# A change to a kernel

A Trainium2 kernel in raw Bass for eight cores. Each change is traced through the code before it is run; then its result is given, and at the end why.

## The inputs

From the reference program:

~~~python
D_MODEL = 1024
BATCH = 4
SEQ = 8192
DEPTH = 1
D_FF = 2816
D_CONV = D_MODEL // 2
D_POOL = D_MODEL - D_CONV
CONV_WIDTH = 31
POOL_WINDOWS = (2, 4, 8, 16)
N_POOL_GROUPS = len(POOL_WINDOWS)
POOL_GROUP = D_POOL // N_POOL_GROUPS
D_IN = 2 * D_CONV + D_POOL
RMS_EPS = 1e-6
LN_EPS = 1e-5
FFN_RES_WEIGHT = 0.5
def setup_inputs(seed: int = 0) -> dict:
    key = jax.random.key(seed)
    ks = jax.random.split(key, 24)
    f32 = jnp.float32
    def nrm(k, shape, fan_in):
        return jax.random.normal(k, shape, f32) * (fan_in ** -0.5)
    def gain(k, n):
        return 1.0 + 0.02 * jax.random.normal(k, (n,), f32)
    def bias(k, n):
        return 0.02 * jax.random.normal(k, (n,), f32)
    return {
        "x": jax.random.normal(ks[0], (BATCH, SEQ, D_MODEL), f32),
        "ffn1_norm": gain(ks[1], D_MODEL),
        "ffn1_w_gate": nrm(ks[2], (D_MODEL, D_FF), D_MODEL),
        "ffn1_w_up": nrm(ks[3], (D_MODEL, D_FF), D_MODEL),
        "ffn1_w_down": nrm(ks[4], (D_FF, D_MODEL), D_FF),
        "mix_norm": gain(ks[5], D_MODEL),
        "w_in": nrm(ks[6], (D_MODEL, D_IN), D_MODEL),
        "conv_dw": nrm(ks[7], (CONV_WIDTH, D_CONV), CONV_WIDTH),
        "conv_dw_b": bias(ks[8], D_CONV),
        "conv_ln_g": gain(ks[9], D_CONV),
        "conv_ln_b": bias(ks[10], D_CONV),
        "conv_pw": nrm(ks[11], (D_CONV, D_CONV), D_CONV),
        "pool_w": nrm(ks[12], (N_POOL_GROUPS, POOL_GROUP, POOL_GROUP), POOL_GROUP),
        "pool_scale": gain(ks[13], D_POOL),
        "w_out": nrm(ks[14], (D_CONV + D_POOL, D_MODEL), D_CONV + D_POOL),
        "ffn2_norm": gain(ks[15], D_MODEL),
        "ffn2_w_gate": nrm(ks[16], (D_MODEL, D_FF), D_MODEL),
        "ffn2_w_up": nrm(ks[17], (D_MODEL, D_FF), D_MODEL),
        "ffn2_w_down": nrm(ks[18], (D_FF, D_MODEL), D_FF),
        "final_norm": gain(ks[19], D_MODEL),
    }
~~~

## The kernel

This version passes the check below. Parts that the changes do not touch are left out, as marked.

~~~python
import numpy as np
import concourse.bass as bass
import concourse.mybir as mybir
from concourse.bass_utils import run_bass_kernel_spmd
F32 = mybir.dt.float32
BF16 = mybir.dt.bfloat16
AF = mybir.ActivationFunctionType
ALU = mybir.AluOpType
D_MODEL = 1024
D_FF = 2816
D_CONV = 512
CONV_W = 31
KC = 8
FCH = 11
CC = 4
HALO = 32
SUBW = 512
TT = 1024
NSLOT = 6
NBANK = 8
NBF = 4
NTMP = 3
NDG = 3
RMS_EPS = 1e-6
LN_EPS = 1e-5
V_FFN1, V_MIX, V_FFN2, V_FIN = 0, 8, 16, 24
V_NORM = (V_FFN1, V_MIX, V_FFN2, V_FIN)
V_CB, V_LNG, V_LNB, V_PSC = 32, 36, 40, 44
V_DW = 48
NV = V_DW + CC * CONV_W
A, B, H = 0, 1, 2
SUB_N = (SUBW, SUBW, HALO)
SUB_SL = (slice(HALO, HALO + SUBW), slice(HALO + SUBW, HALO + TT), slice(0, HALO))
NX = 3
NFIRST = 4
GROUPS = ((0, 4), (4, 4), (8, 3))
class Once:
    def __init__(self, eng):
        self.eng, self.got = eng, {}
    def wait_ge(self, s, v):
        if self.got.get(s.name, 0) < v:
            self.got[s.name] = v
            self.eng.wait_ge(s, v)
def schedule(nt):
    out = []
    early, late = [], []
    def flush(pending):
        out.extend(pending)
        pending.clear()
    def ffn(j, f, subs):
        for s in subs:
            for fc in range(8):
# ... lines 53 to 137 left out
    return out
def bank_table(steps):
    tab = {}
    turns = [0] * NBANK
    held = set()
    at = 0
    def give(lab, hold=False):
        nonlocal at
        while at in held:
            at = (at + 1) % NBANK
        tab[lab] = (at, turns[at])
        turns[at] += 1
        if hold:
            held.add(at)
        at = (at + 1) % NBANK
    for st in steps:
        kind = st[0]
# ... lines 155 to 170 left out
        elif kind in ("norm", "down", "p", "pw", "pool", "wo"):
            give(st)
    return tab
def weight_order(nt):
    out = []
    for j in range(nt):
# ... lines 177 to 198 left out
def build_program(nt=4):
    TOK = nt * TT
    nc = bass.Bass("TRN2", target_bir_lowering=False)
    def din(name, shape):
        return nc.dram_tensor(name, list(shape), F32, kind="ExternalInput").ap()
# ... lines 204 to 206 left out
    ident_d = din("ident", [128, 128])
    W = {}
# ... lines 209 to 213 left out
    W["conv_pw"] = din("conv_pw", [D_CONV, D_CONV])
    W["pool_w"] = din("pool_w", [4 * 128, 128])
    W["w_out"] = din("w_out", [D_MODEL, D_MODEL])
    outT_d = nc.dram_tensor("outT", [D_MODEL, TOK], F32, kind="ExternalOutput").ap()
    WCOLS = HALO + TT
    sb = nc.alloc_sbuf_tensor
    xbuf = [sb(f"x{i}_sb", [128, KC, SUBW], F32) for i in range(NX)]
    xhalo = sb("xh_sb", [128, KC, HALO], F32)
    hT = sb("hT_sb", [128, KC, WCOLS], BF16)
    actT = sb("actT_sb", [128, FCH, WCOLS], BF16)
    wring = [sb(f"wr{i}", [128, 8, 512], BF16) for i in range(NSLOT)]
    bfr = [sb(f"bfr{i}", [128, SUBW], BF16) for i in range(NBF)]
    tmpf = [sb(f"tmpf{i}", [128, SUBW], F32) for i in range(NTMP)]
    stt = [sb(f"stt{i}", [128, SUBW], F32) for i in range(2)]
    lnM = sb("lnM", [128, SUBW], F32)
    lnV = sb("lnV", [128, SUBW], F32)
    ubuf = [sb(f"ubuf{i}", [128, CC, HALO + SUBW], BF16) for i in range(2)]
    pbuf = [sb(f"pbuf{i}", [128, CC, 16 + SUBW], F32) for i in range(2)]
    psc = [sb(f"psc{i}", [128, 16 + SUBW], F32) for i in range(2)]
    flat = actT[:].rearrange("p k c -> p (k c)")
    convo = flat[:, 0:2 * CC * SUBW].bitcast(F32).rearrange("p (k c) -> p k c", k=CC)
    yb = flat[:, 2 * CC * SUBW:3 * CC * SUBW].rearrange("p (k c) -> p k c", k=CC)
    catT = flat[:, 3 * CC * SUBW:5 * CC * SUBW].rearrange("p (k c) -> p k c", k=2 * CC)
    mixed = [sb(f"mixed{i}", [128, SUBW], BF16) for i in range(2)]
    dgr = [sb(f"dgr{i}", [128, 8, 128], BF16) for i in range(NDG)]
    dgp = [sb(f"dgp{i}", [128, 8, 128], BF16) for i in range(NDG)]
    vecs = sb("vecs_sb", [128, NV], F32)
    wh = sb("wh_sb", [128, CC * CONV_W], F32)
    ones = sb("ones_sb", [128, 128], BF16)
    ident = sb("ident_sb", [128, 128], BF16)
    identf = sb("identf_sb", [128, 128], F32)
    epsc = sb("epsc_sb", [128, 2], F32)
    posb = sb("pos_sb", [128, 16], F32)
    rcnt = sb("rcnt_sb", [128, CC, 16], F32)
    fix = sb("fix_sb", [128, 16], F32)
    bank = [nc.alloc_psum_tensor(f"bank{i}", [128, SUBW], F32) for i in range(NBANK)]
    sem = nc.alloc_semaphore
    bank_full = [sem(f"bank_full{i}") for i in range(NBANK)]
    bank_free = [sem(f"bank_free{i}") for i in range(NBANK)]
    w_full = [sem(f"w_full{i}") for i in range(NSLOT)]
    w_first = [[sem(f"w_first{i}_{q}") for q in range(NFIRST)] for i in range(2)]
    x_in = [[sem(f"x_in{i}_{c}") for c in range(KC)] for i in range(NX)]
    xh_in = sem("xh_in")
    x_out = [[sem(f"x_out{i}_{c}") for c in range(KC)] for i in range(NX)]
    c_vecs, c_pos, c_ident = sem("c_vecs"), sem("c_pos"), sem("c_ident")
    const_ready = sem("const_ready")
    sq_done = sem("sq_done")
    sq_used = sem("sq_used")
    rstd_done = sem("rstd_done")
    h_done = sem("h_done")
    fin_done = sem("fin_done")
    dg_done = [sem("dgr_done"), sem("dgp_done")]
    dg_used = [sem("dgr_used"), sem("dgp_used")]
    hist_done = sem("hist_done")
    convo_done = sem("convo_done")
    lnmv_done = sem("lnmv_done")
    lnv_done = sem("lnv_done")
    lnr_done = sem("lnr_done")
    ln_t = sem("ln_t")
    y_done = sem("y_done")
    tree = sem("tree")
    mixed_done = sem("mixed_done")
    steps = schedule(nt)
    BANK = bank_table(steps)
    worder = weight_order(nt)
    WN = {w[0]: n for n, w in enumerate(worder)}
    norms = [st for st in steps if st[0] == "norm"]
    NORM = {st: i for i, st in enumerate(norms)}
    SQ = {}
    for st in steps:
        if st[0] in ("norm", "evac"):
            for c in range(8):
                SQ[st + (c,)] = len(SQ)
    sq_labels = list(SQ)
    SQ_USED = {}
    n_used = 0
    for lab in sq_labels:
        st, c = lab[:-1], lab[-1]
        if st[0] == "norm":
            closes = BANK[st] if c == 7 else None
        else:
            closes = BANK[(("s1", "s2")[c % 2],) + st[1:]] if c >= 6 else None
        if closes is None:
            n_used += 1
            SQ_USED[SQ[lab]] = (sq_used, n_used)
        else:
            SQ_USED[SQ[lab]] = (bank_full[closes[0]], closes[1] + 1)
    TMP = {}
    for st in steps:
        if st[0] in ("up", "ag"):
            TMP[st] = len(TMP)
        elif st[0] == "ln":
            for c in range(CC):
                TMP[st + (c,)] = len(TMP)
    tmp_labels = list(TMP)
    HN = {st: i for i, st in enumerate(st for st in norms if st[2] < 3)}
    FIN = {(st[1], st[3]): i for i, st in enumerate(st for st in norms if st[2] == 3)}
    LN = {(st[1], st[2]): i for i, st in enumerate(st for st in steps if st[0] == "ln")}
    HIST = {(st[1], st[2]): i for i, st in enumerate(st for st in steps if st[0] == "hist")}
    def full_of(lab):
        b, u = BANK[lab]
        return bank_full[b], u + 1
    def free_of(lab):
        b, u = BANK[lab]
        return bank_free[b], u + 1
    def tmp_free(k):
        lab = tmp_labels[k - NTMP]
        if lab[0] == "up":
            return free_of(("upm",) + lab[1:])
        if lab[0] == "ag":
            return free_of(("a",) + lab[1:])
        return y_done, LN[(lab[1], lab[2])] * CC + lab[3] + 1
    def h_label(j, n, s):
        return ("norm", j, n, s)
    def x_of(j, s):
        return xhalo if s == H else xbuf[(2 * j + s) % NX]
    def x_done(j, n, s, c):
        if n == 0:
            if s == H:
                return xh_in, 16
            return x_in[(2 * j + s) % NX][c], 16 * ((2 * j + s) // NX + 1)
        if n == 1:
            return free_of(("down", j, 0, s, 1, c))
        if n == 2:
            return free_of(("wo", j, s, c))
        return free_of(("down", j, 1, s, 1, c))
    def pe_program(t):
        need = Once(t)
        def open_bank(lab):
            b, u = BANK[lab]
            if u:
                need.wait_ge(bank_free[b], u)
            return bank[b], bank_full[b]
        def weights(key, fi=NFIRST - 1):
            n = WN[key]
            if n < 2:
                need.wait_ge(w_first[n][fi], 16)
            else:
                need.wait_ge(w_full[n % NSLOT], 16 * (n // NSLOT + (1 if n % NSLOT > 1 else 0)))
            return wring[n % NSLOT]
        need.wait_ge(const_ready, 4)
        dg_n = [0, 0]
        for st in steps:
            kind, j = st[0], st[1]
            if kind == "norm":
                n = SUB_N[st[3]]
                ps, full = open_bank(st)
                for c in range(KC):
                    q = SQ[st + (c,)]
                    need.wait_ge(sq_done, q + 1)
                    ins = t.matmul(ps[:, 0:n], lhsT=ones[:], rhs=bfr[q % NBF][:, 0:n], start=(c == 0), stop=(c == 7))
                    if c < 7:
                        ins.then_inc(sq_used, 1)
                    else:
                        ins.then_inc(full, 1)
            elif kind == "up":
                _, _, f, s, fc = st
                n, sl = SUB_N[s], SUB_SL[s]
                half, r = divmod(fc, FCH)
                g, fi = divmod(r, 4)
                for nm, key in (("gate", "g"), ("upm", "u")):
                    w = weights((key, j, f, half, g), fi)
                    ps, full = open_bank((nm,) + st[1:])
                    need.wait_ge(h_done, KC * (HN[h_label(j, 2 * f, s)] + 1))
                    for k in range(KC):
                        ins = t.matmul(ps[:, 0:n], lhsT=w[:, k, fi * 128:(fi + 1) * 128], rhs=hT[:, k, sl],
                                       start=(k == 0), stop=(k == KC - 1))
                    ins.then_inc(full, 1)
            elif kind == "down":
                _, _, f, s, half, dc = st
                n, sl = SUB_N[s], SUB_SL[s]
                dg, dl = divmod(dc, 4)
                w0 = weights(("d", j, f, half, dg, 0))
                w1 = weights(("d", j, f, half, dg, 1))
                ps, full = open_bank(st)
                need.wait_ge(*free_of(("upm", j, f, s, half * FCH + FCH - 1)))
                for fl in range(FCH):
                    w = w0 if fl < 8 else w1
                    ins = t.matmul(ps[:, 0:n], lhsT=w[:, fl % 8, dl * 128:(dl + 1) * 128], rhs=actT[:, fl, sl],
                                   start=(fl == 0), stop=(fl == FCH - 1))
                ins.then_inc(full, 1)
            elif kind == "ag":
                _, _, s, c = st
                n, sl = SUB_N[s], SUB_SL[s]
                for nm, key in (("a", "wa"), ("g", "wg")):
# ... lines 399 to 401 left out
                    for k in range(KC):
                        ins = t.matmul(ps[:, 0:n], lhsT=w[:, k, c * 128:(c + 1) * 128], rhs=hT[:, k, sl],
                                       start=(k == 0), stop=(k == KC - 1))
                    ins.then_inc(full, 1)
            elif kind == "p":
                _, _, s, c = st
# ... lines 408 to 410 left out
                for k in range(KC):
                    ins = t.matmul(ps[:, 0:n], lhsT=w[:, k, c * 128:(c + 1) * 128], rhs=hT[:, k, sl],
                                   start=(k == 0), stop=(k == KC - 1))
                ins.then_inc(full, 1)
            elif kind == "conv":
                _, _, s, c = st
# ... lines 417 to 426 left out
                for j0 in range(0, CONV_W, 8):
# ... lines 428 to 435 left out
                    if i < CONV_W - 1:
                        ins.then_inc(dg_used[own], 1)
                    else:
                        ins.then_inc(full, 1)
            elif kind == "evac":
                p1, full1 = open_bank(("s1",) + st[1:])
                p2, full2 = open_bank(("s2",) + st[1:])
                for c in range(2 * CC):
                    q = SQ[st + (c,)]
                    ps, full = (p1, full1) if c % 2 == 0 else (p2, full2)
                    need.wait_ge(sq_done, q + 1)
                    ins = t.matmul(ps[:], lhsT=ones[:], rhs=bfr[q % NBF][:], start=(c < 2), stop=(c >= 6))
                    if c < 6:
                        ins.then_inc(sq_used, 1)
                    else:
                        ins.then_inc(full, 1)
            elif kind == "pw":
                _, _, s, co = st
                w = weights(("pw", j))
                ps, full = open_bank(st)
                need.wait_ge(y_done, CC * (LN[(j, s)] + 1))
                for k in range(CC):
                    ins = t.matmul(ps[:], lhsT=w[:, k, co * 128:(co + 1) * 128], rhs=yb[:, k, :],
                                   start=(k == 0), stop=(k == CC - 1))
                ins.then_inc(full, 1)
            elif kind == "pool":
                _, _, s, g = st
                m = (2 * j + s) * CC + g
                w = weights(("pl", j))
                ps, full = open_bank(st)
                need.wait_ge(mixed_done, m + 1)
                t.matmul(ps[:], lhsT=w[:, g, 0:128], rhs=mixed[m % 2][:], start=True, stop=True).then_inc(full, 1)
            elif kind == "wo":
                _, _, s, dc = st
                w = weights(("wo", j, dc // 4))
                dl = dc % 4
                ps, full = open_bank(st)
                for co in range(CC):
                    need.wait_ge(*free_of(("pw", j, s, co)))
                for g in range(CC):
                    need.wait_ge(*free_of(("pool", j, s, g)))
                for k in range(2 * CC):
                    ins = t.matmul(ps[:], lhsT=w[:, k, dl * 128:(dl + 1) * 128], rhs=catT[:, k, :],
                                   start=(k == 0), stop=(k == 2 * CC - 1))
                ins.then_inc(full, 1)
    def act_program(a):
        need = Once(a)
        need.wait_ge(const_ready, 4)
        need.wait_ge(c_vecs, 16)
        for st in steps:
            kind, j = st[0], st[1]
            if kind == "norm":
                _, _, nn, s = st
                n, sl, i = SUB_N[s], SUB_SL[s], NORM[st]
                for c in range(KC):
                    q = SQ[st + (c,)]
                    need.wait_ge(*x_done(j, nn, s, c))
                    if q >= NBF:
                        need.wait_ge(*SQ_USED[q - NBF])
                    a.activation(out=bfr[q % NBF][:, 0:n], in_=x_of(j, s)[:, c, :], func=AF.Square).then_inc(sq_done, 1)
                need.wait_ge(*full_of(st))
                if i >= 2:
                    old = norms[i - 2]
                    if old[2] < 3:
                        need.wait_ge(h_done, KC * (HN[old] + 1))
                    else:
                        need.wait_ge(fin_done, KC * (FIN[(old[1], old[3])] + 1))
                b = BANK[st][0]
                r = stt[i % 2]
                a.activation(out=r[:, 0:n], in_=bank[b][:, 0:n], func=AF.Ln, scale=1.0 / D_MODEL,
                             bias=epsc[:, 0:1]).then_inc(bank_free[b], 1)
                need.wait_ge(*free_of(st))
                a.activation(out=r[:, 0:n], in_=r[:, 0:n], func=AF.Exp, scale=-0.5).then_inc(rstd_done, 1)
            elif kind == "up":
                n, k = SUB_N[st[3]], TMP[st]
                lab = ("gate",) + st[1:]
                b = BANK[lab][0]
                need.wait_ge(*full_of(lab))
                if k >= NTMP:
                    need.wait_ge(*tmp_free(k))
                a.activation(out=tmpf[k % NTMP][:, 0:n], in_=bank[b][:, 0:n], func=AF.Silu).then_inc(bank_free[b], 1)
            elif kind == "ag":
                n, k = SUB_N[st[2]], TMP[st]
                lab = ("g",) + st[1:]
                b = BANK[lab][0]
                need.wait_ge(*full_of(lab))
                need.wait_ge(*tmp_free(k))
                a.activation(out=tmpf[k % NTMP][:, 0:n], in_=bank[b][:, 0:n], func=AF.Tanh,
                             scale=0.5).then_inc(bank_free[b], 1)
            elif kind == "p":
                _, _, s, c = st
                b = BANK[st][0]
                need.wait_ge(*full_of(st))
                if s == H:
                    a.activation(out=pbuf[0][:, c, 0:16], in_=bank[b][:, 16:32],
                                 func=AF.Identity).then_inc(bank_free[b], 1)
                else:
                    if j > 0:
                        need.wait_ge(mixed_done, (2 * (j - 1) + s + 1) * CC)
                        need.wait_ge(hist_done, 2 * (HIST[(j - 1, s)] + 1))
                    a.activation(out=pbuf[s][:, c, 16:16 + SUBW], in_=bank[b][:],
                                 func=AF.Identity).then_inc(bank_free[b], 1)
            elif kind == "evac":
                s = st[2]
                e = LN[(j, s)]
                for c in range(CC):
                    lab = ("conv", j, s, c)
                    b = BANK[lab][0]
                    need.wait_ge(*full_of(lab))
                    if e > 0:
                        need.wait_ge(ln_t, 2 * CC * e)
                    a.activation(out=convo[:, c, :], in_=bank[b][:], func=AF.Identity,
                                 bias=vecs[:, V_CB + c:V_CB + c + 1]).then_inc(bank_free[b], 1)
                    need.wait_ge(*free_of(lab))
                    q = SQ[st + (2 * c,)]
                    need.wait_ge(*SQ_USED[q - NBF])
                    a.activation(out=bfr[q % NBF][:], in_=convo[:, c, :], func=AF.Copy).then_inc(sq_done, 1)
                    need.wait_ge(*SQ_USED[q + 1 - NBF])
                    a.activation(out=bfr[(q + 1) % NBF][:], in_=convo[:, c, :], func=AF.Square).then_inc(sq_done, 1)
            elif kind == "ln":
                s = st[2]
                e = LN[(j, s)]
                need.wait_ge(*free_of(("s2", j, s)))
                a.activation(out=lnV[:], in_=lnV[:], func=AF.Ln, bias=epsc[:, 1:2]).then_inc(lnv_done, 1)
                need.wait_ge(lnv_done, 2 * e + 1)
                a.activation(out=lnV[:], in_=lnV[:], func=AF.Exp, scale=-0.5).then_inc(lnv_done, 1)
                for c in range(CC):
                    k = TMP[st + (c,)]
                    need.wait_ge(ln_t, 2 * (CC * e + c + 1))
                    if e > 0:
                        need.wait_ge(*full_of(("pw", st[1] if s == B else j - 1, A if s == B else B, CC - 1)))
                    a.activation(out=yb[:, c, :], in_=tmpf[k % NTMP][:], func=AF.Silu,
                                 scale=vecs[:, V_LNG + c:V_LNG + c + 1],
                                 bias=vecs[:, V_LNB + c:V_LNB + c + 1]).then_inc(y_done, 1)
            elif kind == "pw":
                _, _, s, co = st
                b = BANK[st][0]
                need.wait_ge(*full_of(st))
                if (j, s) != (0, A):
                    need.wait_ge(*full_of(("wo", j if s == B else j - 1, A if s == B else B, KC - 1)))
                a.activation(out=catT[:, co, :], in_=bank[b][:], func=AF.Copy).then_inc(bank_free[b], 1)
            elif kind == "pool":
                _, _, s, g = st
                b = BANK[st][0]
                need.wait_ge(*full_of(st))
                a.activation(out=catT[:, CC + g, :], in_=bank[b][:], func=AF.Identity,
                             scale=vecs[:, V_PSC + g:V_PSC + g + 1]).then_inc(bank_free[b], 1)
    def dve_program(v):
        need = Once(v)
        n_tree = [0]
        dg_n = [0]
        psc_n = [0]
        v.memset(ones[:], 1.0).then_inc(const_ready, 1)
        v.memset(epsc[:, 0:1], RMS_EPS).then_inc(const_ready, 1)
        v.memset(epsc[:, 1:2], LN_EPS).then_inc(const_ready, 1)
        for i in range(2):
            v.memset(psc[i][:], 0.0).then_inc(tree, 1)
            n_tree[0] += 1
        need.wait_ge(c_ident, 16)
        v.tensor_copy(out=ident[:], in_=identf[:]).then_inc(const_ready, 1)
        need.wait_ge(c_vecs, 16)
        v.tensor_scalar(out=wh[:], in0=vecs[:, V_DW:V_DW + CC * CONV_W], scalar1=0.5, scalar2=None,
                        op0=ALU.mult).then_inc(const_ready, 1)
        need.wait_ge(c_pos, 16)
        for g in range(CC):
            v.tensor_scalar(out=rcnt[:, g, :], in0=posb[:], scalar1=1.0, scalar2=float(2 ** (g + 1)), op0=ALU.add,
                            op1=ALU.min).then_inc(const_ready, 1)
        need.wait_ge(const_ready, 9)
        v.reciprocal(out=rcnt[:], in_=rcnt[:]).then_inc(const_ready, 1)
        need.wait_ge(const_ready, 10)
        def diag(c):
            for j0 in range(0, CONV_W, 8):
                nj = min(8, CONV_W - j0)
                k = dg_n[0]
                dg_n[0] += 1
                if k >= NDG:
                    need.wait_ge(*DG_USED[0][k - NDG])
                wsl = wh[:, c * CONV_W + j0:c * CONV_W + j0 + nj]
                v.tensor_tensor(out=dgr[k % NDG][:, 0:nj, :], in0=ident[:].unsqueeze(1).to_broadcast([128, nj, 128]),
                                in1=wsl.unsqueeze(2).to_broadcast([128, nj, 128]),
                                op=ALU.mult).then_inc(dg_done[0], 1)
        for st in steps:
            kind, j = st[0], st[1]
            if kind == "norm" and st[2] < 3:
                _, _, nn, s = st
                n, sl, i = SUB_N[s], SUB_SL[s], NORM[st]
                need.wait_ge(rstd_done, i + 1)
                if nn == 0 and j > 0:
                    need.wait_ge(*full_of(("upm", j - 1, 1, s, 2 * FCH - 1)))
                elif nn == 1:
                    need.wait_ge(*full_of(("upm", j, 0, s, 2 * FCH - 1)))
                elif nn == 2:
                    need.wait_ge(*full_of(("p", j, s, CC - 1)))
                for c in range(KC):
                    need.wait_ge(*x_done(j, nn, s, c))
                    col = V_NORM[nn] + c
                    v.scalar_tensor_tensor(out=hT[:, c, sl], in0=x_of(j, s)[:, c, :], scalar=vecs[:, col:col + 1],
                                           in1=stt[i % 2][:, 0:n], op0=ALU.mult, op1=ALU.mult).then_inc(h_done, 1)
            elif kind == "up":
                _, _, f, s, fc = st
                n, sl, k = SUB_N[s], SUB_SL[s], TMP[st]
                half, fl = divmod(fc, FCH)
                lab = ("upm",) + st[1:]
                b = BANK[lab][0]
                need.wait_ge(*full_of(lab))
                need.wait_ge(*free_of(("gate",) + st[1:]))
                if half == 1:
                    need.wait_ge(*full_of(("down", j, f, s, 0, KC - 1)))
                elif f == 1:
                    need.wait_ge(*full_of(("down", j, 0, s, 1, KC - 1)))
                elif j > 0:
                    need.wait_ge(*full_of(("down", j - 1, 1, s, 1, KC - 1)))
                v.tensor_tensor(out=actT[:, fl, sl], in0=bank[b][:, 0:n], in1=tmpf[k % NTMP][:, 0:n],
                                op=ALU.mult).then_inc(bank_free[b], 1)
            elif kind == "down":
                _, _, f, s, half, dc = st
                n = SUB_N[s]
                b = BANK[st][0]
                need.wait_ge(*full_of(st))
                if half == 1:
                    need.wait_ge(*free_of(("down", j, f, s, 0, dc)))
# ... lines 657 to 659 left out
                v.scalar_tensor_tensor(out=xs, in0=bank[b][:, 0:n], scalar=0.5, in1=xs,
                                       op0=ALU.mult, op1=ALU.add).then_inc(bank_free[b], 1)
            elif kind == "ag":
                _, _, s, c = st
                n, k = SUB_N[s], TMP[st]
                b = BANK[("a",) + st[1:]][0]
                need.wait_ge(*full_of(("a",) + st[1:]))
                need.wait_ge(*free_of(("g",) + st[1:]))
                ui = 1 if s == B else 0
                c0 = 0 if s == H else HALO
                if j > 0:
                    need.wait_ge(*full_of(("conv", j - 1, s, c)))
                    need.wait_ge(hist_done, 2 * (HIST[(j - 1, s)] + 1))
                v.scalar_tensor_tensor(out=ubuf[ui][:, c, c0:c0 + n], in0=tmpf[k % NTMP][:, 0:n], scalar=1.0,
                                       in1=bank[b][:, 0:n], op0=ALU.add, op1=ALU.mult).then_inc(bank_free[b], 1)
            elif kind == "conv" and st[3] < 2:
                diag(st[3])
            elif kind == "ln":
                s = st[2]
                e = LN[(j, s)]
                b1, b2 = BANK[("s1", j, s)][0], BANK[("s2", j, s)][0]
                need.wait_ge(*full_of(("s1", j, s)))
                if e > 0:
                    need.wait_ge(ln_t, 2 * CC * e)
                v.tensor_scalar(out=lnM[:], in0=bank[b1][:], scalar1=1.0 / D_CONV, scalar2=None,
                                op0=ALU.mult).then_inc(bank_free[b1], 1)
                need.wait_ge(*free_of(("s1", j, s)))
                v.tensor_tensor(out=lnV[:], in0=lnM[:], in1=lnM[:], op=ALU.mult).then_inc(lnmv_done, 1)
                need.wait_ge(lnmv_done, e + 1)
                need.wait_ge(*full_of(("s2", j, s)))
                v.scalar_tensor_tensor(out=lnV[:], in0=bank[b2][:], scalar=1.0 / D_CONV, in1=lnV[:], op0=ALU.mult,
                                       op1=ALU.subtract).then_inc(bank_free[b2], 1)
# ... lines 692 to 694 left out
                for c in range(CC):
# ... lines 696 to 702 left out
                    v.tensor_tensor(out=tmpf[k % NTMP][:], in0=tmpf[k % NTMP][:], in1=lnM[:],
                                    op=ALU.add).then_inc(ln_t, 1)
            elif kind == "pool":
                _, _, s, g = st
                m = (2 * j + s) * CC + g
                L = 16 + SUBW
# ... lines 709 to 711 left out
                elif j > 0:
                    need.wait_ge(hist_done, 2 * (HIST[(j - 1, B)] + 1))
                else:
                    need.wait_ge(*free_of(("p", 0, H, g)))
                src, sh = pbuf[s][:, g, :], 1
                for _lvl in range(g + 1):
                    to = psc[psc_n[0] % 2]
                    psc_n[0] += 1
                    need.wait_ge(tree, n_tree[0])
                    v.tensor_tensor(out=to[:, sh:L], in0=src[:, sh:L], in1=src[:, 0:L - sh],
                                    op=ALU.add).then_inc(tree, 1)
                    n_tree[0] += 1
                    src, sh = to, sh * 2
                need.wait_ge(tree, n_tree[0])
                if m >= 2:
                    m0 = m - 2
                    need.wait_ge(*full_of(("pool", m0 // (2 * CC), (m0 // CC) % 2, m0 % CC)))
                first = j == 0 and s == A
                ins = v.scalar_tensor_tensor(out=mixed[m % 2][:], in0=src[:, 16:16 + SUBW], scalar=1.0 / 2 ** (g + 1),
                                             in1=pbuf[s][:, g, 16:16 + SUBW], op0=ALU.mult, op1=ALU.subtract)
                ins.then_inc(tree if first else mixed_done, 1)
                if first:
                    n_tree[0] += 1
                    need.wait_ge(tree, n_tree[0])
                    v.tensor_tensor(out=fix[:], in0=src[:, 16:32], in1=rcnt[:, g, :], op=ALU.mult).then_inc(tree, 1)
                    n_tree[0] += 1
                    need.wait_ge(tree, n_tree[0])
                    v.tensor_tensor(out=mixed[m % 2][:, 0:16], in0=fix[:], in1=pbuf[s][:, g, 16:32],
                                    op=ALU.subtract).then_inc(mixed_done, 1)
            elif kind == "wo":
                _, _, s, dc = st
                xs = x_of(j, s)[:, dc, :]
                b = BANK[st][0]
                need.wait_ge(*full_of(st))
                need.wait_ge(*free_of(("down", j, 0, s, 1, dc)))
                v.tensor_tensor(out=xs, in0=bank[b][:], in1=xs,
                                op=ALU.add).then_inc(bank_free[b], 1)
            elif kind == "out":
                s = st[2]
                xs = x_of(j, s)
                nst = ("norm", j, 3, s)
                need.wait_ge(rstd_done, NORM[nst] + 1)
                for c in range(KC):
                    need.wait_ge(*x_done(j, 3, s, c))
                    v.scalar_tensor_tensor(out=xs[:, c, :], in0=xs[:, c, :], scalar=vecs[:, V_FIN + c:V_FIN + c + 1],
                                           in1=stt[NORM[nst] % 2][:], op0=ALU.mult, op1=ALU.mult).then_inc(fin_done, 1)
    DG_USED = ([], [])
    dg_count = [0, 0]
    for st in steps:
        if st[0] == "conv":
            own = 1 if st[3] >= 2 else 0
            for q in range(4):
# ... lines 764 to 766 left out
                else:
                    DG_USED[own].append(full_of(st))
    def pool_program(p):
        need = Once(p)
        w_n = [0]
        dg_n = [0]
        def load_weights(upto):
            while w_n[0] < min(upto, len(worder)):
                n = w_n[0]
                w_n[0] += 1
                if n >= NSLOT:
                    need.wait_ge(*full_of(worder[n - NSLOT][6]))
                _, name, r0, nk, c0, ncols, _ = worder[n]
                src = W[name][r0:r0 + nk * 128, c0:c0 + ncols].rearrange("(k p) c -> p k c", p=128)
                p.dma_start(out=wring[n % NSLOT][:, 0:nk, 0:ncols], in_=src).then_inc(w_full[n % NSLOT], 16)
        def first_weights(piece):
            cols = slice(piece * 128, (piece + 1) * 128)
            for n, name in enumerate(("ffn1_g", "ffn1_u")):
                src = W[name][:, cols].rearrange("(k p) c -> p k c", p=128)
                p.dma_start(out=wring[n][:, :, cols], in_=src).then_inc(w_first[n][piece], 16)
        first_weights(0)
        for c in range(KC):
# ... lines 789 to 794 left out
        load_weights(NSLOT)
        need.wait_ge(const_ready, 10)
        for st in steps:
            kind, j = st[0], st[1]
            if kind == "hist":
# ... lines 800 to 805 left out
                if s == B or j > 0:
                    jj = j if s == B else j - 1
                    for c in range(CC):
                        need.wait_ge(*full_of(("conv", jj, nu, c)))
                p.tensor_copy(out=ubuf[nu][:, :, 0:HALO], in_=ubuf[s][:, :, SUBW:SUBW + HALO]).then_inc(hist_done, 1)
                for c in range(CC):
                    need.wait_ge(*free_of(("p", j, s, c)))
                if s == B or j > 0:
                    need.wait_ge(mixed_done, (2 * jj + nu + 1) * CC)
                p.tensor_copy(out=pbuf[nu][:, :, 0:16], in_=pbuf[s][:, :, SUBW:SUBW + 16]).then_inc(hist_done, 1)
            elif kind == "conv" and st[3] >= 2:
                _, _, s, c = st
                if s == A and c == 2:
                    load_weights(WN[("wo", j, 1)] + 3)
                for j0 in range(0, CONV_W, 8):
# ... lines 821 to 825 left out
                    wsl = wh[:, c * CONV_W + j0:c * CONV_W + j0 + nj]
                    p.tensor_tensor(out=dgp[k % NDG][:, 0:nj, :],
                                    in0=ident[:].unsqueeze(1).to_broadcast([128, nj, 128]),
                                    in1=wsl.unsqueeze(2).to_broadcast([128, nj, 128]),
                                    op=ALU.mult).then_inc(dg_done[1], 1)
            elif kind == "up":
                _, _, f, s, fc = st
                if s == B and fc == 2 * FCH - 1:
                    load_weights(WN[("wp", j)] + 1 if f == 0 else WN[("d", j, 1, 1, 1, 1)] + 3)
        load_weights(len(worder))
    def sp_program(e):
        need = Once(e)
        e.dma_start(out=identf[:], in_=ident_d).then_inc(c_ident, 16)
        e.dma_start(out=vecs[:], in_=vecs_d).then_inc(c_vecs, 16)
        e.dma_start(out=posb[:], in_=pos_d).then_inc(c_pos, 16)
        for st in steps:
            kind, j = st[0], st[1]
            if kind == "load":
                s = st[2]
                i, turn = (2 * j + s) % NX, (2 * j + s) // NX
                if s == H:
                    for piece in range(NFIRST):
                        need.wait_ge(w_first[1][piece], 16)
                    e.dma_start(out=xhalo[:], in_=xT_d[:, 0:HALO].rearrange("(k p) c -> p k c", p=128)).then_inc(xh_in, 16)
                    continue
                if j == 0 and s == B:
                    for piece in range(NFIRST):
                        need.wait_ge(w_first[1][piece], 16)
                if j == 1 and s == A:
                    need.wait_ge(*full_of(("down", 0, 0, B, 0, 0)))
                d0 = HALO + j * TT + s * SUBW
                for c in range(KC):
                    if turn > 0:
                        need.wait_ge(x_out[i][c], 16 * turn)
                    e.dma_start(out=xbuf[i][:, c, :],
                                in_=xT_d[c * 128:(c + 1) * 128, d0:d0 + SUBW]).then_inc(x_in[i][c], 16)
            elif kind == "out":
                s = st[2]
                i = (2 * j + s) % NX
                t0 = j * TT + s * SUBW
                for c in range(KC):
                    need.wait_ge(fin_done, KC * FIN[(j, s)] + c + 1)
                    e.dma_start(out=outT_d[c * 128:(c + 1) * 128, t0:t0 + SUBW],
                                in_=xbuf[i][:, c, :]).then_inc(x_out[i][c], 16)
        for i in range(NX):
            for c in range(KC):
                need.wait_ge(x_out[i][c], 16 * ((2 * nt - 1 - i) // NX + 1))
# ... lines 873 to 879 left out
_CACHE = {}
def _pack_vecs(ffn1_norm, mix_norm, ffn2_norm, final_norm, conv_dw_b, conv_ln_g, conv_ln_b, pool_scale, conv_dw):
    v = np.zeros((128, NV), np.float32)
    def put(col, a):
        a = np.asarray(a, np.float32)
        k = a.shape[0] // 128
        v[:, col:col + k] = a.reshape(k, 128).T
# ... lines 887 to 897 left out
def kernel(x, ffn1_norm, ffn1_w_gate, ffn1_w_up, ffn1_w_down, mix_norm, w_in,
# ... lines 899 to 904 left out
    TOK = T // per_b
# ... lines 906 to 941 left out
~~~

## The check

Each version is built for the chip and then run in the instruction-level simulator with its race detector on. The run must end, and the outputs must be finite and agree with the reference within bounds. A version can fail by a data race, a semaphore race, a deadlock, NaN or inf, wrong values, a read of memory that it has not written, or a refusal by the build. The simulator fills memory that was never written with NaN and refuses most reads of bytes that still belong to an earlier tile. The race detector takes semaphore waits and drains, with what follows from them, as order. Queue order serves between TensorE's matmuls and transposes, except in the row-tile case below; on another engine it does not order a compute instruction's write after an earlier compute instruction's read, whatever the distance. It also counts as data races, when nothing orders them, two engines on one PSUM bank and 32-partition quadrant, reads included; two matmuls from different row tiles of one tiling mode into one bank and quadrant; and two Pool instructions in which different Q7 cores both read or both write the same 16 partitions, the cores being counted from each operand's start partition. A wait on an engine's compute instruction covers its earlier compute instructions. Most reads of SBUF or PSUM bytes last written under another tensor's name are refused, padding included.

## Change 1, to the kernel above

~~~diff
--- before.py
+++ after.py
@@ -19,6 +19,7 @@
 NSLOT = 6
 NBANK = 8
 NBF = 4
+NSQ = 3
 NTMP = 3
 NDG = 3
 RMS_EPS = 1e-6
@@ -223,6 +224,9 @@
     actT = sb("actT_sb", [128, FCH, WCOLS], BF16)
     wring = [sb(f"wr{i}", [128, 8, 512], BF16) for i in range(NSLOT)]
     bfr = [sb(f"bfr{i}", [128, SUBW], BF16) for i in range(NBF)]
+    sqf = [sb(f"sqf{i}", [128, SUBW], F32) for i in range(NSQ)]
+    sqsum = sb("sqsum", [128, SUBW], F32)
+    sqb = [sb(f"sqb{i}", [128, SUBW], BF16) for i in range(2)]
     tmpf = [sb(f"tmpf{i}", [128, SUBW], F32) for i in range(NTMP)]
     stt = [sb(f"stt{i}", [128, SUBW], F32) for i in range(2)]
     lnM = sb("lnM", [128, SUBW], F32)
@@ -233,15 +237,15 @@
     flat = actT[:].rearrange("p k c -> p (k c)")
     convo = flat[:, 0:2 * CC * SUBW].bitcast(F32).rearrange("p (k c) -> p k c", k=CC)
     yb = flat[:, 2 * CC * SUBW:3 * CC * SUBW].rearrange("p (k c) -> p k c", k=CC)
+    mixed = [flat[:, (20 + i) * SUBW:(21 + i) * SUBW] for i in range(2)]
     catT = flat[:, 3 * CC * SUBW:5 * CC * SUBW].rearrange("p (k c) -> p k c", k=2 * CC)
-    mixed = [sb(f"mixed{i}", [128, SUBW], BF16) for i in range(2)]
     dgr = [sb(f"dgr{i}", [128, 8, 128], BF16) for i in range(NDG)]
     dgp = [sb(f"dgp{i}", [128, 8, 128], BF16) for i in range(NDG)]
     vecs = sb("vecs_sb", [128, NV], F32)
     wh = sb("wh_sb", [128, CC * CONV_W], F32)
     ones = sb("ones_sb", [128, 128], BF16)
     ident = sb("ident_sb", [128, 128], BF16)
-    identf = sb("identf_sb", [128, 128], F32)
+    identf = lnM[:, 0:128]
     epsc = sb("epsc_sb", [128, 2], F32)
     posb = sb("pos_sb", [128, 16], F32)
     rcnt = sb("rcnt_sb", [128, CC, 16], F32)
@@ -259,6 +263,8 @@
     const_ready = sem("const_ready")
     sq_done = sem("sq_done")
     sq_used = sem("sq_used")
+    nsq_done = sem("nsq_done")
+    nsq_added = sem("nsq_added")
     rstd_done = sem("rstd_done")
     h_done = sem("h_done")
     fin_done = sem("fin_done")
@@ -281,7 +287,7 @@
     NORM = {st: i for i, st in enumerate(norms)}
     SQ = {}
     for st in steps:
-        if st[0] in ("norm", "evac"):
+        if st[0] == "evac":
             for c in range(8):
                 SQ[st + (c,)] = len(SQ)
     sq_labels = list(SQ)
@@ -289,10 +295,7 @@
     n_used = 0
     for lab in sq_labels:
         st, c = lab[:-1], lab[-1]
-        if st[0] == "norm":
-            closes = BANK[st] if c == 7 else None
-        else:
-            closes = BANK[(("s1", "s2")[c % 2],) + st[1:]] if c >= 6 else None
+        closes = BANK[(("s1", "s2")[c % 2],) + st[1:]] if c >= 6 else None
         if closes is None:
             n_used += 1
             SQ_USED[SQ[lab]] = (sq_used, n_used)
@@ -310,6 +313,8 @@
     FIN = {(st[1], st[3]): i for i, st in enumerate(st for st in norms if st[2] == 3)}
     LN = {(st[1], st[2]): i for i, st in enumerate(st for st in steps if st[0] == "ln")}
     HIST = {(st[1], st[2]): i for i, st in enumerate(st for st in steps if st[0] == "hist")}
+    def sq_sums(i, c):
+        return 7 * i + max(c, 1)
     def full_of(lab):
         b, u = BANK[lab]
         return bank_full[b], u + 1
@@ -358,14 +363,9 @@
             if kind == "norm":
                 n = SUB_N[st[3]]
                 ps, full = open_bank(st)
-                for c in range(KC):
-                    q = SQ[st + (c,)]
-                    need.wait_ge(sq_done, q + 1)
-                    ins = t.matmul(ps[:, 0:n], lhsT=ones[:], rhs=bfr[q % NBF][:, 0:n], start=(c == 0), stop=(c == 7))
-                    if c < 7:
-                        ins.then_inc(sq_used, 1)
-                    else:
-                        ins.then_inc(full, 1)
+                i = NORM[st]
+                need.wait_ge(nsq_added, sq_sums(i, KC - 1))
+                t.matmul(ps[:, 0:n], lhsT=ones[:], rhs=sqb[i % 2][:, 0:n], start=True, stop=True).then_inc(full, 1)
             elif kind == "up":
                 _, _, f, s, fc = st
                 n, sl = SUB_N[s], SUB_SL[s]
@@ -464,7 +464,7 @@
                 w = weights(("pl", j))
                 ps, full = open_bank(st)
                 need.wait_ge(mixed_done, m + 1)
-                t.matmul(ps[:], lhsT=w[:, g, 0:128], rhs=mixed[m % 2][:], start=True, stop=True).then_inc(full, 1)
+                t.matmul(ps[:], lhsT=w[:, g, 0:128], rhs=mixed[m % 2], start=True, stop=True).then_inc(full, 1)
             elif kind == "wo":
                 _, _, s, dc = st
                 w = weights(("wo", j, dc // 4))
@@ -488,11 +488,11 @@
                 _, _, nn, s = st
                 n, sl, i = SUB_N[s], SUB_SL[s], NORM[st]
                 for c in range(KC):
-                    q = SQ[st + (c,)]
+                    q = KC * i + c
                     need.wait_ge(*x_done(j, nn, s, c))
-                    if q >= NBF:
-                        need.wait_ge(*SQ_USED[q - NBF])
-                    a.activation(out=bfr[q % NBF][:, 0:n], in_=x_of(j, s)[:, c, :], func=AF.Square).then_inc(sq_done, 1)
+                    if q >= NSQ:
+                        need.wait_ge(nsq_added, sq_sums(*divmod(q - NSQ, KC)))
+                    a.activation(out=sqf[q % NSQ][:, 0:n], in_=x_of(j, s)[:, c, :], func=AF.Square).then_inc(nsq_done, 1)
                 need.wait_ge(*full_of(st))
                 if i >= 2:
                     old = norms[i - 2]
@@ -548,9 +548,11 @@
                                  bias=vecs[:, V_CB + c:V_CB + c + 1]).then_inc(bank_free[b], 1)
                     need.wait_ge(*free_of(lab))
                     q = SQ[st + (2 * c,)]
-                    need.wait_ge(*SQ_USED[q - NBF])
+                    if q >= NBF:
+                        need.wait_ge(*SQ_USED[q - NBF])
                     a.activation(out=bfr[q % NBF][:], in_=convo[:, c, :], func=AF.Copy).then_inc(sq_done, 1)
-                    need.wait_ge(*SQ_USED[q + 1 - NBF])
+                    if q + 1 >= NBF:
+                        need.wait_ge(*SQ_USED[q + 1 - NBF])
                     a.activation(out=bfr[(q + 1) % NBF][:], in_=convo[:, c, :], func=AF.Square).then_inc(sq_done, 1)
             elif kind == "ln":
                 s = st[2]
@@ -592,7 +594,7 @@
             v.memset(psc[i][:], 0.0).then_inc(tree, 1)
             n_tree[0] += 1
         need.wait_ge(c_ident, 16)
-        v.tensor_copy(out=ident[:], in_=identf[:]).then_inc(const_ready, 1)
+        v.tensor_copy(out=ident[:], in_=identf).then_inc(const_ready, 1)
         need.wait_ge(c_vecs, 16)
         v.tensor_scalar(out=wh[:], in0=vecs[:, V_DW:V_DW + CC * CONV_W], scalar1=0.5, scalar2=None,
                         op0=ALU.mult).then_inc(const_ready, 1)
@@ -616,9 +618,20 @@
                                 op=ALU.mult).then_inc(dg_done[0], 1)
         for st in steps:
             kind, j = st[0], st[1]
-            if kind == "norm" and st[2] < 3:
+            if kind == "norm":
                 _, _, nn, s = st
                 n, sl, i = SUB_N[s], SUB_SL[s], NORM[st]
+                for c in range(1, KC):
+                    need.wait_ge(nsq_done, KC * i + c + 1)
+                    if sq_sums(i, c) > 1:
+                        need.wait_ge(nsq_added, sq_sums(i, c) - 1)
+                    if c == KC - 1 and i >= 2:
+                        need.wait_ge(*full_of(norms[i - 2]))
+                    v.tensor_tensor(out=(sqb[i % 2] if c == KC - 1 else sqsum)[:, 0:n],
+                                    in0=(sqf[KC * i % NSQ] if c == 1 else sqsum)[:, 0:n],
+                                    in1=sqf[(KC * i + c) % NSQ][:, 0:n], op=ALU.add).then_inc(nsq_added, 1)
+                if nn == 3:
+                    continue
                 need.wait_ge(rstd_done, i + 1)
                 if nn == 0 and j > 0:
                     need.wait_ge(*full_of(("upm", j - 1, 1, s, 2 * FCH - 1)))
@@ -727,7 +740,7 @@
                     m0 = m - 2
                     need.wait_ge(*full_of(("pool", m0 // (2 * CC), (m0 // CC) % 2, m0 % CC)))
                 first = j == 0 and s == A
-                ins = v.scalar_tensor_tensor(out=mixed[m % 2][:], in0=src[:, 16:16 + SUBW], scalar=1.0 / 2 ** (g + 1),
+                ins = v.scalar_tensor_tensor(out=mixed[m % 2], in0=src[:, 16:16 + SUBW], scalar=1.0 / 2 ** (g + 1),
                                              in1=pbuf[s][:, g, 16:16 + SUBW], op0=ALU.mult, op1=ALU.subtract)
                 ins.then_inc(tree if first else mixed_done, 1)
                 if first:
@@ -835,7 +848,7 @@
         load_weights(len(worder))
     def sp_program(e):
         need = Once(e)
-        e.dma_start(out=identf[:], in_=ident_d).then_inc(c_ident, 16)
+        e.dma_start(out=identf, in_=ident_d).then_inc(c_ident, 16)
         e.dma_start(out=vecs[:], in_=vecs_d).then_inc(c_vecs, 16)
         e.dma_start(out=posb[:], in_=pos_d).then_inc(c_pos, 16)
         for st in steps:
~~~

### Trace

1. Hunks in order.
- `NSQ = 3`: a new constant.
- New tensors `sqf` (3 × [128, 512] F32), `sqsum` (F32) and `sqb` (2 × BF16).
- `mixed` becomes two slices of `flat` (the `actT` bytes), and `identf` becomes `lnM[:, 0:128]`.
- Semaphores `nsq_done` and `nsq_added`.
- `SQ` and `SQ_USED` number only the evac squares. `sq_sums` is added.
- PE norm: eight matmuls over `bfr` become one over `sqb`.
- ACT norm: squares go to `sqf`, gated by `nsq_added`.
- ACT evac: the waits are guarded by `q >= NBF`.
- DVE: the norm branch now runs for all four norms, does seven adds, and leaves early for `nn == 3`.
- `mixed[...]` and `identf` lose their `[:]` where used whole.

2. Space, in bytes per partition.
- Before: xbuf 49152, xhalo 1024, hT 16896, actT 23232, wring 49152, bfr 4096, tmpf 6144, stt 4096, lnM and lnV 4096, ubuf 8704, pbuf 16896, psc 4224, mixed 2048, dgr and dgp 12288, vecs 688, wh 496, ones and ident 512, identf 512, and 392 for epsc, posb, rcnt and fix. The sum is 204648.
- The change adds 6144 + 2048 + 2048 and removes 2048 + 512, a net 7680, which gives 212328.
- The Trainium skill's SBUF page gives about 208 KiB usable. The margin is about 500 bytes. Rounding epsc, vecs and wh up to 32 bytes costs 24 + 16 + 16 = 56. It fits, narrowly.

3. Do ACT's squares overrun `sqf`? The add for c has number 7i + c, and chunk 0 is consumed by add 7i + 1; this is `7 * i + max(c, 1)`.
- Norm 0: q = 0, 1, 2 have no wait. q = 3 (slot 0) waits `sq_sums(0, 0)` = 1, q = 4 waits 1, q = 5 waits 2, q = 7 waits 4.
- Norm 1: q = 8 (slot 2) replaces chunk 5 and waits 5. q = 10 (slot 1) replaces chunk 7 and waits 7. q = 11 (slot 2) replaces q = 8, which is chunk 0 of norm 1, and waits 8, the add numbered 7 + 1.
- Each overwrite follows the add that read the slot. That add followed the slot's previous write through `nsq_done`, so the ACT-to-ACT write order is carried too.

4. DVE adds. For i = 0, c = 1: waits `nsq_done` 2, reads `sqf[0]` and `sqf[1]`, writes `sqsum`. c = 2 waits `nsq_done` 3 and `nsq_added` 1. c = 7 waits 8 and 6, and writes `sqb[0]`. For i = 1, c = 1: reads `sqf[8 % 3]` = slot 2 and `sqf[0]`, and waits `nsq_added` 7, so the last reader of `sqsum` has completed before it is replaced. The read-after-write that a DVE queue does not secure is met by the explicit `nsq_added` wait each time.

5. `sqb` reuse: `full_of(norms[i - 2])` precedes the write for i ≥ 2, and that semaphore is raised by the matmul that read the slot. PE waits `sq_sums(i, 7)` = 7i + 7 before its matmul. Halo norms use `0:n` with n = 32 in the square, the adds and the matmul, so no unwritten column is read. SBUF F32 inputs with a BF16 output, and a BF16 moving operand, are ordinary. One matmul with `start=True, stop=True` sums the partitions, and the result differs from the old one only in rounding.

6. Removed waits. Norm no longer touches `sq_done`, `sq_used` or `bfr`. With evac alone, q = 0..3 are first uses; q = 4 waits for q = 0 via `sq_used` 1. The second evac's q = 8 replaces q = 4, `sq_used` 5, and q = 10 replaces q = 6, the closing matmul of s1. PE's `sq_done >= q + 1` still counts exactly the ACT increments.
The old chain also kept DVE from overwriting x before ACT's squares had read it. Now DVE itself waits `nsq_done` up to 8i + 8 in the same step, before any later down, wo or out write. That holds.

7. Can this deadlock? PE norm now needs DVE to reach that step, and ACT can run only three squares ahead of it.
- DVE before the step waits on PE, ACT and Pool work that its lines label with the same or earlier work: `free_of(("gate",)...)`, `rstd_done`, `full_of(...)`, `hist_done`.
- For nn < 3 DVE already stopped here for `rstd_done`, which needed the same ACT and PE norm.
- For nn = 3 only `nsq_done` is new. ACT's squares wait `free_of(("down", j, 1, s, 1, c))`, raised by DVE's own down evacuations, which come earlier if norm 3 follows its downs. `continue` leaves the Exp to be awaited in `out`. ACT's later `fin_done` wait stands after its squares, so the adds do not depend on it.
No cycle appears in the printed lines. The order itself is in `schedule`, partly left out.

8. `identf` on `lnM`. The DMA writes it, `c_ident` 16 is awaited, and `tensor_copy` reads it and raises `const_ready`. Could the first `lnM` write in `ln` race with that read, since queue order does not cover a write after a read? DVE's `need.wait_ge(const_ready, 9)` counts 3 memsets, the copy, `wh` and 4 `rcnt`. All nine are needed, so the copy is complete. The bytes carry `lnM`'s name in both uses.

9. `mixed` on `actT`. Element ranges in `flat` (11 × 1056 = 11616): convo 0..4096, yb 4096..6144, catT 6144..10240, mixed 10240..10752 and 10752..11264. There is no overlap among them and the end is inside. In `actT` terms this is chunk 9 from offset 736 and chunk 10 from 0 to 704, touching A, B and the halo.

10. Is `mixed` freed before ffn2 overwrites it? PE's `wo` waits `free_of(("pool", j, s, g))` for all g, so each pool matmul read precedes that half's wo. `up` with f = 1 writes chunks 5 to 9 over catT before or with chunks 9 and 10, so any order that saves catT from those writes saves `mixed` also: its readers finish before catT's. In the slots themselves, `full_of(("pool", ...))` of m − 2 stays.

11. Is `mixed` written too early, while a down of ffn1 still reads chunks 9 and 10? DVE's down branch waits `full_of(st)` for every dc and s, so a pool step listed after all those downs is ordered behind the reads, and the earlier `up` writes are ordered too. The pool branch's printed waits (`hist_done`, `free_of(("p", 0, H, g))`, tree, `full_of(("pool", ...))`) do not name a down of the other half. The protection is therefore the step order. What is seen: convo, written by ACT for A's evac, already covers chunks 0 to 3 of both halves, so A's conv evacuation must lie behind B's downs in the passing version. Whether pool A lies there too is in `schedule`, lines left out. No printed line places it earlier.

12. Remaining places: `mixed[m % 2][:, 0:16]` slices an access pattern legally, with the existing `tree` wait before it; the pool matmul still waits `mixed_done`; `nsq_*` each have one incrementing engine.

13. Weighing. The rotation, counts, space and constant aliasing all close on printed lines. The riskiest access is the DVE write of `mixed` into `actT` bytes. Behind it stands the `need.wait_ge(*full_of(st))` of DVE's down branch, provided pool steps follow both halves' downs. If they did not, wrong values would be the first failure: PE waits `mixed_done` before it reaches the later downs, so their reads are ordered but find `mixed`. The forecast is a pass, with that reservation.

Verdict before the run: it passes the check (chance of passing: 77 in 100).

### Result

The version passed the check. It also gave the right result on a Trainium2 chip.

## Why change 1 passed

A near version failed with a data race:

~~~text
RaceCondition: Single-core race (core 0)
WRITE(actT_sb) without proper synchronization with prior op WRITE(actT_sb) which is Activation instruction #167, but this WRITE is only synchronized with Activation instructions through #165.
Prior Instruction I-13917 : ACT Activation out=[dt.bfloat16@actT_sb_set+5120:[[11616, 128], [1, 512]]] in=[dt.float32@tmpf2_set:[[512, 128], [1, 512]], dt.float32@vecs_sb_set+42:[[172, 128], [1, 1]], dt.float32@vecs_sb_set+38:[[172, 128], [1, 1]], 0] func=ActivationFunctionType.Silu  update:S[y_done]++1
[cut]
~~~

From that version to this one:

~~~diff
--- before.py
+++ after.py
@@ -238,5 +238,5 @@
     convo = flat[:, 0:2 * CC * SUBW].bitcast(F32).rearrange("p (k c) -> p k c", k=CC)
     yb = flat[:, 2 * CC * SUBW:3 * CC * SUBW].rearrange("p (k c) -> p k c", k=CC)
-    mixed = [flat[:, (10 + i) * SUBW:(11 + i) * SUBW] for i in range(2)]
+    mixed = [flat[:, (20 + i) * SUBW:(21 + i) * SUBW] for i in range(2)]
     catT = flat[:, 3 * CC * SUBW:5 * CC * SUBW].rearrange("p (k c) -> p k c", k=2 * CC)
     dgr = [sb(f"dgr{i}", [128, 8, 128], BF16) for i in range(NDG)]
~~~

The easiest place to break was the new home of `mixed`: it stopped being its own tensor and became two slices of `flat`, the bytes of `actT`, which also hold `convo`, `yb` and `catT`. The line that keeps it right is `mixed = [flat[:, (20 + i) * SUBW:(21 + i) * SUBW] for i in range(2)]`: elements 10240 to 11264, after `catT` ends at 10240 and inside the 11616 of a row.

The near version used `(10 + i) * SUBW`, elements 5120 to 6144, exactly chunks 2 and 3 of `yb` (4096 to 6144). Its message names I-13917, ACT's Silu writing `actT_sb_set+5120`, 512 wide, with vecs columns 42 and 38. Those are `V_LNB + 2` and `V_LNG + 2`, so it is `yb[:, 2, :]`. The later write is not named, but the one line that differs moves only `mixed`, which only DVE writes, and slot 1 starts at 5632, so it is a DVE write to slot 0, which starts at the same element. The pool branch's printed lines wait for no `y_done`.

The deciding rule comes from the check and the message: two engines' writes to the same bytes need a semaphore wait between them. In the passing version these two writes share no bytes, so none is needed.

The trace in hindsight. Step 9 decided it: its five ranges, recounted, are disjoint and end inside the 11616 elements, and the disjointness is precisely what the near version broke. Step 7 is false where it says that for nn = 3 only `nsq_done` is new: the adds there also wait for DVE's own `nsq_added` and, for i ≥ 2, for PE through `need.wait_ge(*full_of(norms[i - 2]))`; the passing run shows that these waits end. The space total of 212328 bytes, the `sqf` rotation, the `sq_used` counts and the nine `const_ready` increments also recount correctly. Steps 7, 10 and 11 leaned on the order in `schedule`, whose lines are partly left out; the passing run settles, for the checker, the doubt of step 11 whether a pool step could overwrite `actT` under a pending ffn1 down.

To carry over. When a separate buffer is moved into slices of a shared tensor, compute each alias's element range and compare it with every other alias live at that time; an overlap needs semaphore waits or explicit drains that put the later write behind the earlier alias's writer and readers.
